# A change to a kernel

A Trainium2 kernel in Tile. Each change is traced through the code before it is run; then its result is given, and at the end why.

## The inputs

From the reference program:

~~~python
D_MODEL = 1024
BATCH = 1
SEQ = 128
DEPTH = 2
DEC_BATCH = 1
DEC_SEQ = 512
PAST_LEN = 128
GRID_W = 64
N_BRANCH = 4
BRANCH_W = 512
H_A = 8
N_A = 64
LORA_W = 64
LORA_A = 64
RWKV_GN_EPS = 64e-5
H_B = 8
NOPE = 64
ROPE = 32
VDIM = 64
Q_LORA = 256
KV_LORA = 128
ROPE_BASE = 10000.0
Q_BLOCK = 128
G_C = 4
CHUNK = 128
G_D = 4
NORM_EPS = 1e-6
IN_W = 5728
SHIFT_W = 1728
IN_SPLITS = (512, 1024, 1536, 1600, 1664, 1728, 2240, 2496, 2624, 2656, 3168, 3680, 4192, 4704, 5216)
kernel_name = 'hybrid_rwkv_mla_gmlp_fnet_diffusion_step'
~~~

The reference program's inputs, by name, type and shape:

~~~text
x_prompt: float32 [1, 128, 1024]
x_sample: float32 [1, 512, 1024]
state_rwkv_fwd: float32 [1, 2, 8, 64, 64]
state_rwkv_bwd: float32 [1, 2, 8, 64, 64]
cache_mla_ckv: float32 [1, 2, 128, 128]
cache_mla_krope: float32 [1, 2, 128, 32]
c: float32 [1, 1024]
c_ctx: float32 [1024]
norm_g: float32 [2, 1024]
w_ada: float32 [2, 1024, 3072]
b_ada: float32 [2, 3072]
w_in: float32 [2, 1024, 5728]
shift_mu: float32 [2, 1728]
rwkv_w0: float32 [2, 2, 512]
rwkv_w_up: float32 [2, 2, 64, 512]
rwkv_a0: float32 [2, 2, 512]
rwkv_a_up: float32 [2, 2, 64, 512]
rwkv_k_k: float32 [2, 512]
rwkv_k_a: float32 [2, 512]
rwkv_r_k: float32 [2, 8, 64]
rwkv_ln_g: float32 [2, 512]
rwkv_ln_b: float32 [2, 512]
mla_q_norm: float32 [2, 256]
mla_w_q_up: float32 [2, 256, 768]
mla_kv_norm: float32 [2, 128]
mla_w_kv_up: float32 [2, 128, 1024]
gmlp_ln_g: float32 [2, 512]
gmlp_ln_b: float32 [2, 512]
gmlp_w_s: float32 [2, 4, 128, 128]
gmlp_b_s: float32 [2, 4, 128]
w_branch: float32 [2, 4, 512, 1024]
w_merge: float32 [2, 1024, 4096]
b_merge: float32 [2, 4096]
w_out: float32 [2, 1024, 1024]
final_norm_g: float32 [1024]
~~~

## The kernel

This version passes the check below. Parts that the changes do not touch are left out, as marked.

~~~python
import math
from contextlib import ExitStack, contextmanager
import concourse.bass as bass
import concourse.tile as tile
from concourse import mybir
from concourse._compat import with_exitstack
F32 = mybir.dt.float32
F32R = mybir.dt.float32r
F16 = mybir.dt.float16
AF = mybir.ActivationFunctionType
ALU = mybir.AluOpType
PSUM = bass.MemoryType.PSUM
DRAM = bass.MemoryType.DRAM
AX = mybir.AxisListType
D = 1024
T = 640
TC = 128
TL = 512
L = 2
NORM_EPS = 1e-6
GN_EPS = 64e-5
RATE_A = 1.3
RATE_R = 1.03
RATE_M = 0.4
DECAY = math.exp(-0.5)
SEGS = ((0, TC, 2), (TC, TL, 8))
VEC = {}
_o = 0
for _n, _c in (("ng", 8), ("bada", 48), ("mu", 14), ("kk", 4), ("ka", 4), ("rk", 4), ("lng", 4), ("lnb", 4),
               ("qn", 2), ("kvn", 1), ("bm", 32), ("wa0", 16)):
    VEC[_n] = (_o, _c)
    _o += _c
NV = _o
C_IDENT = 0
C_BLK = 128
C_MASKG = 256
C_LMASK = 384
C_M1T = C_LMASK + 6 * 64
C_I64 = C_M1T + 64
C_SEL = C_I64 + 64
NC_ = C_SEL + 2
@with_exitstack
def trunk(ctx: ExitStack, tc: tile.TileContext, A: dict, O: dict, dbg: dict):
    nc = tc.nc
    mm = nc.tensor.matmul
    V, S_, G = nc.vector, nc.scalar, nc.gpsimd
    cst = ctx.enter_context(tc.tile_pool(name="cst", bufs=1))
    lay = ctx.enter_context(tc.tile_pool(name="lay", bufs=2))
    wp = ctx.enter_context(tc.tile_pool(name="wp", bufs=3))
    hp_ = ctx.enter_context(tc.tile_pool(name="hp", bufs=1))
    ev = ctx.enter_context(tc.tile_pool(name="ev", bufs=1))
    dr = ctx.enter_context(tc.tile_pool(name="dr", bufs=1, space=DRAM))
    xpool = ctx.enter_context(tc.tile_pool(name="xp", bufs=1))
    cur = {}
    @contextmanager
    def banks(nd, nm, ns=0, no=0):
        with ExitStack() as es:
            for key, n in (("d", nd), ("m", nm), ("s", ns), ("o", no)):
                if n:
                    cur[key] = es.enter_context(tc.tile_pool(name="p" + key, bufs=n, space=PSUM))
            yield
    def bank1():
        return cur["m"].tile([128, 512], F32, tag="m1", name="m1")
    def dense_ps():
        return cur["d"].tile([128, 512], F32, tag="d", name="dps")
    def score_ps():
        return cur["s"].tile([128, 2, 512], F32, tag="s", name="sps")
    def tmp(n=T, tag="t"):
        return ev.tile([128, T], F32, tag=tag, name=tag, bufs=5 if tag == "t" else 2)[:, :n]
    def run(g):
        while True:
            try:
                next(g)
            except StopIteration as e:
                return e.value
    def mix(main, side, rate):
        owed = 0.0
        nm = ns = 0
        for _ in main:
            owed += rate
            nm += 1
            while owed >= 1.0:
                if next(side, 7) != 7: ns += 1
                owed -= 1.0
        print("MIX", nm, ns, rate)
    con = cst.tile([128, NC_], F32, name="con")
    ident = con[:, C_IDENT:C_IDENT + 128]
    blk = con[:, C_BLK:C_BLK + 128]
# ... lines 89 to 93 left out
    ones = cst.tile([128, 128], F32, name="ones")
    G.memset(ones, 1.0)
    i16 = cst.tile([128, 64], F16, name="i16")
    smask = cst.tile([128, 256], F32, name="smask")
    G.memset(smask, 1.0)
    G.memset(smask.rearrange("p (c t) -> p c t", t=64)[:, :, 0:1], 0.0)
    rope = cst.tile([128, TL], F32, name="rope")
    fng = cst.tile([128, 8], F32, name="fng")
    cond = cst.tile([128, 8, 2], F32, name="cond")
    nc.sync.dma_start(cond, A["cond"])
    nc.sync.dma_start(con, A["consts"])
    cth = cst.tile([128, 8, 2], F32, name="cth")
    S_.activation(cth, cond, AF.Tanh, scale=0.5)
    V.scalar_tensor_tensor(cth, cth, 1.0, cond, op0=ALU.add, op1=ALU.mult)
    V.tensor_scalar_mul(cth, cth, 0.5)
    condS = cst.tile([128, 8, 4], F32R, name="condS")
    V.tensor_copy(condS[:, :, 0:2], cth)
    V.tensor_sub(condS[:, :, 2:4], cth, condS[:, :, 0:2].bitcast(F32))
    cond4 = cst.tile([128, 8, 4], F32, name="cond4")
    G.memset(cond4, 0.0)
    V.tensor_copy(cond4[:, :, 0:2], cth)
    def split(hi, lo, src, leng=None):
        S_.copy(hi, src)
        (leng or G).tensor_sub(lo, src, hi.bitcast(F32))
    def wload(src, n, leng=None):
        raw = wp.tile([128, 512], F32, tag="wr", name="wr", bufs=3)
        nc.sync.dma_start(raw[:, :n], src)
        hi = wp.tile([128, 512], F32R, tag="wh", name="wh", bufs=3)
        lo = wp.tile([128, 512], F32R, tag="wl", name="wl", bufs=3)
        split(hi[:, :n], lo[:, :n], raw[:, :n], leng)
        return hi, lo
    HALVES = (slice(0, 320), slice(320, 640))
    def dense(src, K, act, use, step=2):
        ahi, alo = act
        w = [wload(src[:, k * 128:(k + 4) * 128], 512) for k in range(0, K, 4)]
        for q in HALVES:
            ps = dense_ps()[:, :320]
            for k in range(K):
                hi, lo = w[k // 4]
                c = slice(k % 4 * 128, k % 4 * 128 + 128)
                mm(ps, hi[:, c], ahi(k)[:, q], start=(k == 0), stop=False)
                mm(ps, hi[:, c], alo(k)[:, q], start=False, stop=False)
                mm(ps, lo[:, c], ahi(k)[:, q], start=False, stop=(k == K - 1))
                if k + 1 == K:
                    use(q, ps)
                if (k + 1) % step == 0:
                    yield
    def v2(t):
        return t.rearrange("p (b n) -> p b n", b=2)
    def rsqrt(out, x, n=T):
        t = tmp(n)
        S_.activation(out, x, AF.Abs_reciprocal_sqrt)
        V.tensor_mul(t, out, out)
        V.scalar_tensor_tensor(t, t, -0.5, x, op0=ALU.mult, op1=ALU.mult)
        V.scalar_tensor_tensor(out, t, 1.5, out, op0=ALU.add, op1=ALU.mult)
    def colsum(lhs, rhs, use):
        for q in HALVES:
            ps = bank1()[:, :320]
            mm(ps, lhs, rhs[:, q], start=True, stop=True)
            use(q, ps)
    def tap(name, ap):
        if name in dbg:
            nc.sync.dma_start(dbg[name], ap)
    spill = [dr.tile([5, 128, 16, 128], F32, name=f"spill{l}") for l in range(L)]
    odr = [dr.tile([4, 4, 128, T], F32, name=f"odr{l}") for l in range(L)]
    thdr = [dr.tile([5, 128, 16, 128], F32, name=f"thdr{l}") for l in range(L)]
    zdr = [dr.tile([24, 128, T], F32, name=f"zdr{l}") for l in range(L)]
    xdr = dr.tile([8, 128, T], F32, name="xdr")
    lp = {}
    def layer_params(l):
        vec = lay.tile([128, NV], F32, tag="vec", name="vec")
        nc.sync.dma_start(vec, A["vec"][l])
        def g(n):
            o, c = VEC[n]
            return vec[:, o:o + c]
        p = {n: g(n) for n in VEC}
        d = lay.tile([128, 14 + 14 + 4 + 4 + 32 + 16], F32, tag="der", name="der")
# ... lines 171 to 178 left out
        p["mod"] = lay.tile([128, 24, 2], F32, tag="mod", name="mod")
        lp[l] = p
    def ada(l, ns, leng=None, first=None):
        p = lp[l]
        for n in ns:
            ps = bank1()
            for k in range(8):
                if first is None:
                    hi, lo = wload(A["w_ada"][l, n, k // 2, :, 512 * (k % 2):512 * (k % 2) + 512], 512, leng)
                else:
                    if k % 2 == 0:
                        raw2 = first.tile([128, 1024], F32, tag="ar", name="ar", bufs=6)
                        nc.sync.dma_start(raw2, A["w_ada"][l, n, k // 2])
                    raw = raw2[:, 512 * (k % 2):512 * (k % 2) + 512]
                    if k % 4 == 3:
                        mm(ps[0:4, :], cond4[:, k, :], raw, start=False, stop=(k == 7))
                        continue
                    hi = first.tile([128, 512], F32R, tag="ah", name="ah", bufs=5)
                    lo = first.tile([128, 512], F32R, tag="al", name="al", bufs=5)
                    if k == 6:
                        V.tensor_copy(hi, raw)
                    else:
                        S_.copy(hi, raw)
                    (G if k in (1, 4) else V).tensor_sub(lo, raw, hi.bitcast(F32))
                mm(ps[0:4, :], condS[:, k, :], hi, start=(k == 0), stop=False)
                mm(ps[0:4, :], condS[:, k, :], lo, start=False, stop=(k == 7))
                if k < 7:
                    yield
            row = tmp(512)[0:4, :]
            S_.copy(row, ps[0:4, :])
            yield
            ps = bank1()
            for q in range(4):
                mm(ps[:, 2 * q:2 * q + 2], row[:, 128 * q:128 * q + 128], sel, start=True, stop=True)
            m = p["mod"][:, 4 * n:4 * n + 4, :].rearrange("p m s -> p (m s)")
            V.tensor_add(m, ps[:, 0:8], p["bada"][:, 8 * n:8 * n + 8])
            yield
    def layer(l, xt, acc):
        p = lp[l]
        mod = p["mod"]
        h_hi = hp_.tile([128, 8, T], F32R, tag="hhi", name="hhi")
        h_lo = hp_.tile([128, 8, T], F32R, tag="hlo", name="hlo")
        s1 = lay.tile([128, 8, 2], F32, tag="s1", name="s1")
# ... lines 222 to 240 left out
        if l == 0:
            with tc.tile_pool(name="ada0", bufs=1) as ap_:
# ... lines 243 to 250 left out
        H = (lambda k: h_hi[:, k, :], lambda k: h_lo[:, k, :])
        def win(c, use):
            return dense(A["w_in"][l, c], 8, H, use)
        def copied(c, out):
            return win(c, lambda q, ps: S_.copy(out[:, q], ps))
        def shifted(c, out):
            z = tmp()
            yield from copied(c, z)
            s = tmp()
            V.tensor_add(s[:, 1:T - 1], z[:, 0:T - 2], z[:, 2:T])
            G.tensor_copy(s[:, 0:T:TC][:, 0:2], z[:, 1:T:TC][:, 0:2])
            G.tensor_copy(s[:, TC - 1:T:TL], z[:, TC - 2:T - 1:TL])
            S_.mul(z, z, p["omu"][:, c:c + 1])
            V.scalar_tensor_tensor(out, s, p["hmu"][:, c:c + 1], z, op0=ALU.mult, op1=ALU.add)
        def silu2(c, out):
            def use(q, ps):
                S_.activation(out[:, q], ps, AF.Tanh, scale=0.5)
                V.scalar_tensor_tensor(out[:, q], out[:, q], 1.0, ps, op0=ALU.add, op1=ALU.mult)
            return win(c, use)
        def to_spill(row, src):
            nc.sync.dma_start(spill[l][:, :, row, :].rearrange("c p t -> p c t"),
                              src.rearrange("p (c t) -> p c t", t=128))
        def put_o(n, kc, t):
            nc.sync.dma_start(odr[l][n, kc], t)
        def zget(i):
            t = tmp()
            nc.sync.dma_start(t, zdr[l][i])
            return t
        def low_rank(kp, src, w):
            for d in range(2):
                x2 = kp.tile([128, T], F32R, tag="x2", name="x2")
                t = tmp()[0:64, :]
                fn = (AF.Tanh, AF.Copy)[w]
                row = 64 if (d == 1 and w == 0) else 0
                for t0, n, _ in SEGS:
                    o = t[:, t0:t0 + n]
                    S_.activation(o if d == 0 else o[:, ::-1], src[row:row + 64, t0:t0 + n], fn)
                S_.copy(x2[0:64, :], t)
                V.tensor_sub(x2[64:128, :], t, x2[0:64, :].bitcast(F32))
                yield
                for hp in range(4):
                    hi, lo = wload(A["lora_up"][l, d, w, :, 128 * hp:128 * hp + 128], 128)
                    row = 8 * d + 4 * w + hp
                    th = tmp()
                    for q in HALVES:
                        ps = dense_ps()[:, :320]
                        mm(ps, hi[:, 0:128], x2[:, q], start=True, stop=False)
                        mm(ps, lo[0:64, 0:128], x2[0:64, q], start=False, stop=True)
                        S_.activation(th[:, q], ps, AF.Tanh, scale=0.5, bias=p["wah"][:, row:row + 1])
                    nc.sync.dma_start(thdr[l][:, :, row, :].rearrange("c p t -> p c t"), th.rearrange("p (c t) -> p c t", t=128))
                    yield
        def proj_rkv(kp, z13):
            def unit(c, k, sq):
                rn = tmp()
                colsum(blk, sq, lambda q, ps: V.tensor_scalar_max(sq[:, q], ps, 1e-24))
                rsqrt(rn, sq)
                kh = kp.tile([128, T], F32, tag="kh", name="kh", bufs=1)
                V.scalar_tensor_tensor(kh, k, p["kkn"][:, c:c + 1], rn, op0=ALU.mult, op1=ALU.mult)
                to_spill(12 + c, kh)
            z = kp.tile([128, T], F32, tag="lr", name="wd")
            yield from shifted(12, z)
            yield
            late = None
            rows = seq(low_rank(kp, z, 0), low_rank(kp, z13, 1))
            for c in (4, 5, 6, 7, 0, 1, 2, 3, 8, 9, 10, 11):
                z = kp.tile([128, T], F32, tag="k", name="rkv")
                yield from shifted(c, z)
                to_spill(c, z)
                for _ in range(2):
                    if next(rows, 1) is None:
                        yield
                if late is not None:
                    unit(*late)
                    late = None
                if 4 <= c < 8:
                    sq = kp.tile([128, T], F32, tag="sq", name="sq", bufs=1)
                    S_.activation(sq, z, AF.Square, scale=p["kk"][:, c - 4:c - 3])
                    late = (c - 4, z, sq)
                yield
        def fill():
            for base, c0 in ((16, 29), (20, 37), (12, 25), (4, 33), (8, 41), (0, 17)):
                for c in range(4):
                    z = tmp(tag="f")
                    if c0 in (25, 29):
                        yield from win(c0 + c, lambda q, ps: S_.activation(z[:, q], ps, AF.Gelu_apprx_tanh))
                    elif c0 == 37:
                        yield from copied(c0 + c, z)
                    else:
                        yield from silu2(c0 + c, z)
                    nc.sync.dma_start(zdr[l][base + c], z)
                    yield
        def attention(z13, heads_begin):
            with tc.tile_pool(name=f"at{l}", bufs=1) as ap_, tc.tile_pool(name=f"a2{l}", bufs=2) as a2:
                z = z13
                yield from shifted(13, z)
                nc.sync.dma_start(O["krope"][l], z[64:96, 0:TC])
                xa = xpool.tile([128, 8, T], F32, tag="x", name="xa")
                att = xa[:, 0:4, :]
                kr = xa[:, 6:8, :].rearrange("p a t -> p (a t)")[:, 0:768]
                nc.sync.dma_start(kr[64:96, T:768], A["ckrope"][l])
                S_.copy(kr[64:96, 0:TC], z[64:96, 0:TC])
                rt = tmp(TL)
                V.tensor_mul(rt[64:96, :], z[96:128, TC:T], rope[96:128, :])
                V.tensor_mul(kr[64:96, TC:T], z[64:96, TC:T], rope[64:96, :])
                V.tensor_add(kr[64:96, TC:T], kr[64:96, TC:T], rt[64:96, :])
                kt_hi = [ap_.tile([96, 768], F32R, name=f"kthi{j}") for j in range(2)]
                kt_lo = [ap_.tile([96, 768], F32R, name=f"ktlo{j}") for j in range(2)]
                for j in range(2):
                    S_.copy(kt_hi[j][64:96, :], kr[64:96, :])
                    V.tensor_sub(kt_lo[j][64:96, :], kr[64:96, :], kt_hi[j][64:96, :].bitcast(F32))
                yield
                def normed(cs, gain, n):
                    raw = xa[:, 4:6, :]
                    sq = tmp()
                    for i, c in enumerate(cs):
                        yield from copied(c, raw[:, i, :])
                        s2 = sq if i == 0 else tmp()
                        S_.activation(s2, raw[:, i, :], AF.Square)
                        if i:
                            V.tensor_add(sq, sq, s2)
                        yield
                    colsum(ones, sq, lambda q, ps: V.tensor_scalar(sq[:, q], ps, 1.0 / n, NORM_EPS, op0=ALU.mult, op1=ALU.add))
                    rs = tmp()
                    rsqrt(rs, sq)
                    for i in range(len(cs)):
                        V.scalar_tensor_tensor(raw[:, i, :], raw[:, i, :], gain[:, i:i + 1], rs, op0=ALU.mult, op1=ALU.mult)
                    return raw
                ck = yield from normed((14,), p["kvn"], 128)
                nc.sync.dma_start(O["ckv"][l], ck[:, 0, 0:TC])
                cc = tmp(TC)
                nc.sync.dma_start(cc, A["cckv"][l])
                ck_hi = ap_.tile([128, 768], F32R, name="ckhi")
                ck_lo = ap_.tile([128, 768], F32R, name="cklo")
                split(ck_hi[:, 0:T], ck_lo[:, 0:T], ck[:, 0, :], V)
                split(ck_hi[:, T:768], ck_lo[:, T:768], cc, V)
                q = yield from normed((15, 16), p["qn"], 256)
                q_hi = ap_.tile([128, 2, T], F32R, name="qhi")
                q_lo = ap_.tile([128, 2, T], F32R, name="qlo")
                for i in range(2):
                    split(q_hi[:, i, :], q_lo[:, i, :], q[:, i, :], V)
                def values(vhalf):
                    v_hi = a2.tile([128, 6, 256], F32R, tag="vhi", name="vhi", bufs=1)
                    v_lo = a2.tile([128, 6, 256], F32R, tag="vlo", name="vlo", bufs=1)
                    wv_hi, wv_lo = wload(A["w_v"][l, :, 256 * vhalf:256 * vhalf + 256], 256, V)
                    for tt in range(6):
                        ps = bank1()[:, 0:256]
                        c_h, c_l = ck_hi[:, 128 * tt:128 * tt + 128], ck_lo[:, 128 * tt:128 * tt + 128]
                        mm(ps, c_h, wv_hi[:, 0:256], start=True, stop=False)
                        mm(ps, c_h, wv_lo[:, 0:256], start=False, stop=False)
                        mm(ps, c_l, wv_hi[:, 0:256], start=False, stop=True)
                        S_.copy(v_hi[:, tt, :], ps)
                        V.tensor_sub(v_lo[:, tt, :], ps, v_hi[:, tt, :].bitcast(F32))
                    return v_hi, v_lo
                scale = 96.0 ** -0.5
                def keys(pr):
                    wk_hi, wk_lo = wload(A["w_k"][l, pr], 128, V)
                    for i in range(2):
                        q = slice(i * 384, i * 384 + 384)
                        ps = bank1()[:, :384]
                        mm(ps, wk_hi[:, 0:128], ck_hi[:, q], start=True, stop=False)
                        mm(ps, wk_hi[:, 0:128], ck_lo[:, q], start=False, stop=False)
                        mm(ps, wk_lo[:, 0:128], ck_hi[:, q], start=False, stop=True)
                        for j in range(2):
                            src, dh = ps[64 * j:64 * j + 64, :], kt_hi[j][0:64, q]
                            S_.copy(dh, src)
                            V.tensor_sub(kt_lo[j][0:64, q], src, dh.bitcast(F32))
                def queries(hd):
                    wq_hi, wq_lo = wload(A["w_q"][l, hd], 256, V)
                    qf = tmp()[0:96, :]
                    rt = tmp(TL)
                    for i, q in enumerate(HALVES):
                        ps = bank1()[:, :320]
                        for k in range(2):
                            w1, w2 = wq_hi[:, 128 * k:128 * k + 128], wq_lo[:, 128 * k:128 * k + 128]
                            mm(ps, w1, q_hi[:, k, q], start=(k == 0), stop=False)
                            mm(ps, w1, q_lo[:, k, q], start=False, stop=False)
                            mm(ps, w2, q_hi[:, k, q], start=False, stop=(k == 1))
                        S_.copy(qf[0:64, q], ps[0:64, :])
                        if i == 0:
                            S_.copy(qf[64:96, 0:TC], ps[64:96, 0:TC])
                        a, o = ((TC, 0), (0, 192))[i]
                        V.tensor_mul(rt[64:96, o:o + 320 - a], ps[96:128, a:], rope[96:128, o:o + 320 - a])
                        V.tensor_mul(qf[64:96, TC + o:TC + o + 320 - a], ps[64:96, a:], rope[64:96, o:o + 320 - a])
                    V.tensor_add(qf[64:96, TC:T], qf[64:96, TC:T], rt[64:96, :])
                    qh_hi = a2.tile([96, T], F32R, tag="qh", name="qhh")
                    qh_lo = a2.tile([96, T], F32R, tag="ql", name="qhl")
                    split(qh_hi, qh_lo, qf, V)
                    return qh_hi, qh_lo
                def scores(j, qh, b):
                    k0, kn = (0, TC) if b == 0 else (TC, T)
                    ps = score_ps()
                    hn = kn if b == 0 else 320
# ... lines 443 to 447 left out
                    st = a2.tile([128, 4], F32, tag="st", name="st", bufs=4)
                    V.tensor_reduce(st[:, 0:1], sv, axis=AX.XY, op=ALU.max)
                    V.tensor_scalar_mul(st[:, 1:2], st[:, 0:1], -scale)
                    pe = a2.tile([128, T], F32, tag="pe", name="pe", bufs=8) if b else a2.tile([128, TC], F32, tag="pc", name="pc")
# ... lines 452 to 456 left out
                def weighted(pn, vv, pr, j, kt, o):
                    n = 1 if kt == 0 else 4
                    tp = bank1()
                    for b in range(n):
                        src = pn[0][:, 0:128] if kt == 0 else pn[1 + b][:, 128 * (kt - 1):128 * kt]
                        nc.tensor.transpose(tp[:, 128 * b:128 * b + 128], src, ident)
                    ph = a2.tile([128, 512], F32R, tag="ph", name="ph")
                    pl = a2.tile([128, 512], F32R, tag="pl", name="pl")
                    w = 128 * n
                    S_.copy(ph[:, 0:w], tp[:, 0:w])
                    V.tensor_sub(pl[:, 0:w], tp[:, 0:w], ph[:, 0:w].bitcast(F32))
                    vc0 = 128 * (pr % 2)
                    vh, vl = (t[:, kt, vc0:vc0 + 128] for t in vv)
                    if kt == 0:
                        oc = bank1()
                    out = oc[:, 0:TC] if kt == 0 else o
                    first, last = kt < 2, kt in (0, 5)
                    mm(out, vh, ph[:, 0:w], start=first, stop=False)
                    mm(out, vl, ph[:, 0:w], start=False, stop=False)
                    mm(out, vh, pl[:, 0:w], start=False, stop=last)
                    if last:
                        r = slice(64 * j, 64 * j + 64)
                        S_.copy(att[r, pr, 0:TC] if kt == 0 else att[r, pr, TC:T], out[r, :])
                prev = None
                yield
                heads_begin()
                vals = None
                for hd in range(9):
                    pr, j = hd // 2, hd % 2
                    if hd < 8:
                        if j == 0:
                            keys(pr)
                        qh = queries(hd)
                        if hd == 0:
                            vals = values(0)
                    pn = []
                    if prev is not None:
                        o = cur["o"].tile([128, 512], F32, tag="o", name="ops")
                    for b in range(6):
                        if hd < 8 and b < 5:
                            pn.append(scores(j, qh, b))
                        if prev is not None:
                            weighted(*prev, b, o)
                        yield
                    if hd == 4:
                        vals = values(1)
                    prev = (pn, vals, pr, j)
                tap(f"att{l}", att)
                for c in range(4):
                    sg = tmp()
                    yield from silu2(21 + c, sg)
                    V.scalar_tensor_tensor(sg, sg, 0.5, att[:, c, :], op0=ALU.mult, op1=ALU.mult)
                    put_o(1, c, sg)
                    yield
        def recurrence(y):
            with tc.tile_pool(name=f"rw{l}", bufs=1) as rw:
                units = [(u, j) for u in range(4) for j in range(2)]
                HALF = (slice(0, 64), slice(64, 128))
                def t1k(name, shape=(128, 4, 64), dt=F32):
                    return rw.tile(list(shape), dt, tag="t1", name=name, bufs=10)
                def t2k(name, shape):
                    return rw.tile([128] + list(shape), F32, tag="t2", name=name, bufs=2)
                def t05(name):
                    return rw.tile([128, 4, 64], F16, tag="th", name=name, bufs=3)
                def keep(name, shape, dt=F32):
                    return rw.tile([128] + list(shape), dt, tag="k" + name, name=name, bufs=3)
                def b3(ps):
                    return ps[:, 0:256].rearrange("p (a t) -> p a t", t=64)
                def bc(ap, n):
                    return ap[:, None, :].to_broadcast([128, n, ap.shape[-1]])
                def intra(seg, i, d):
                    t0, n, nch = SEGS[seg]
                    c0 = t0 // 64
                    ch = c0 + (i if d == 0 else nch - 1 - i)
                    first = i < nch // 2
                    if i % 2 == 0:
                        rk = rw.tile([128, 16, 128], F32, tag="rk", name="rk", bufs=3)
                        nc.sync.dma_start(rk, spill[l][ch // 2])
                        th = rw.tile([128, 8, 128], F32, tag="thl", name="thl", bufs=3)
# ... lines 536 to 538 left out
                    def inp(kind):
                        a = rk[:, 4 * kind:4 * kind + 4, 64 * (ch % 2):64 * (ch % 2) + 64]
                        return a if d == 0 else a[:, :, ::-1]
# ... lines 542 to 549 left out
                    P = rw.tile([128, 4, 65], F32, tag="P", name="P", bufs=2)
# ... lines 551 to 553 left out
                    IP = t1k("IP")
                    S_.activation(IP, L3, AF.Exp, scale=-1.0)
                    PC = keep("PC", (4,))
# ... lines 557 to 562 left out
                    Ks = rw.tile([128, 4, 3, 64], F32, tag="Ks", name="Ks", bufs=2)
# ... lines 564 to 578 left out
                    ZZ = keep("ZZ", (4, 2, 64))
# ... lines 580 to 582 left out
                    GK = keep("GK", (2, 4, 64))
                    GR = keep("GR", (2, 4, 64))
# ... lines 585 to 594 left out
                    A16 = rw.tile([128, 4, 64], F16, tag="A16", name="A16", bufs=3)
# ... lines 596 to 601 left out
                    KT = keep("KT", (4, 2, 64))
# ... lines 603 to 607 left out
                    XZ = t1k("XZ", (128, 2, 4, 64), F16)
# ... lines 609 to 617 left out
                    for lev in range(1, 6):
# ... lines 619 to 626 left out
                        for u, j in units:
                            rr = HALF[j]
                            mm(ps[rr, 64 * u:64 * u + 64], XZ[rr, 1, u, :], T1[rr, u, :], start=True, stop=True)
                            mm(ps[rr, 256 + 64 * u:256 + 64 * u + 64], T1[rr, u, :], XZ[rr, 1, u, :], start=True, stop=True)
                        old = XZ
                        XZ = t1k("XZ", (128, 2, 4, 64), F16) if lev < 5 else t2k("XZf", (2, 4, 64))
# ... lines 633 to 637 left out
                    for u, j in units:
                        rr = HALF[j]
                        mm(ps[rr, 64 * u:64 * u + 64], GK[rr, j, u, :], XZ[rr, 0, u, :], start=True, stop=True)
                    V.tensor_add(Dm, Dm, b3(ps))
                    yield
                    ps = bank1()
                    for u, j in units:
                        rr = HALF[j]
                        mm(ps[rr, 64 * u:64 * u + 64], Dm[rr, u, :], XZ[rr, 1, u, :], start=True, stop=True)
                    Z1 = keep("Z1", (4, 64))
                    V.tensor_add(Z1, XZ[:, 1], b3(ps))
                    for j in range(2):
                        G.tensor_copy(GK[HALF[j], j], Qs[HALF[j], :, 0, :])
                    return Qs, ZZ, GK, GR, Z1, KT, PC, ch, first
                def chain(it, d, St):
                    Qs, ZZ, GK, GR, Z1, KT, PC, ch, first = it
                    V.tensor_copy(ZZ[0:64, :, 0, :], St[0:64])
                    S_.copy(ZZ[64:128, :, 1, :], St[64:128])
                    ps = bank1()
                    for u, j in units:
                        mm(ps[HALF[j], 64 * u:64 * u + 64], GK[:, j, u, :], ZZ[:, u, j, :], start=True, stop=True)
                    R = t1k("R")
                    S_.copy(R, b3(ps))
                    yield
                    ps = bank1()
                    for u, j in units:
                        rr = HALF[j]
                        mm(ps[rr, 64 * u:64 * u + 64], Z1[rr, u, :], R[rr, u, :], start=True, stop=True)
                    V.tensor_copy(ZZ[0:64, :, 0, :], b3(ps)[0:64])
                    S_.copy(ZZ[64:128, :, 1, :], b3(ps)[64:128])
                    yield
                    ps = bank1()
                    for u, j in units:
                        mm(ps[HALF[j], 64 * u:64 * u + 64], KT[:, u, j, :], ZZ[:, u, j, :], start=True, stop=True)
                    Sn = rw.tile([128, 4, 64], F32, tag="S", name="S", bufs=4)
                    V.tensor_add(Sn, St, b3(ps))
                    V.tensor_mul(Sn, Sn, PC[:, :, None].to_broadcast([128, 4, 64]))
                    yield
                    ps = bank1()
                    for u, j in units:
                        rr = HALF[j]
                        mm(ps[rr, 64 * u:64 * u + 64], St[rr, u, :], Qs[rr, u, 1, :], start=(u == 0), stop=False, skip_group_check=True)
                    for u, j in units:
                        mm(ps[HALF[j], 64 * u:64 * u + 64], ZZ[:, u, j, :], GR[:, j, u, :], start=False, stop=(u == 3), skip_group_check=True)
                    dst = y[:, :, 64 * ch:64 * ch + 64]
                    if d == 1:
                        dst = dst[:, :, ::-1]
                    if first:
                        S_.copy(dst, b3(ps))
                    else:
                        V.tensor_add(dst, dst, b3(ps))
                    return Sn
                pair = {}
                jobs = [(s_, i, d) for s_ in range(2) for i in range(SEGS[s_][2]) for d in range(2)]
                state, done, active, chains = {}, {}, [], []
                order = list(jobs)
                nact, since = 3, 99
                while order or active or chains or jobs:
                    if jobs and len(active) < nact and since >= 8:
                        jb = jobs.pop(0)
                        active.append((jb, intra(*jb)))
                        since = 0
                    since += 1
                    if order and len(chains) < 2 and order[0] in done and not any(c[0][0] == order[0][0] and c[0][2] == order[0][2] for c in chains):
                        s_, i, d = jb = order.pop(0)
                        if i == 0:
                            t = rw.tile([128, 4, 64], F32, tag="S", name="S0", bufs=4)
                            if s_ == 0:
                                G.memset(t, 0.0)
                            else:
                                nc.sync.dma_start(t, A["state"][l, :, 4 * d:4 * d + 4, :])
                            state[s_, d] = t
                        chains.append((jb, chain(done.pop(jb), d, state[s_, d])))
                    for lst in (chains, active):
                        for e in list(lst):
                            try:
                                next(e[1])
                            except StopIteration as ex:
                                lst.remove(e)
                                s_, i, d = e[0]
                                if lst is active:
                                    done[e[0]] = ex.value
                                else:
# ... lines 721 to 724 left out
        def gmlp():
            with tc.tile_pool(name=f"cd{l}", bufs=1) as c1, tc.tile_pool(name=f"ce{l}", bufs=2) as c2:
                vg = c1.tile([128, 4, T], F32, name="vg")
                for c in range(4):
                    nc.sync.dma_start(vg[:, c, :], zdr[l][16 + c])
                gg = c1.tile([128, 2, 512], F32, name="gg")
                nc.sync.dma_start(gg, A["gmlp_ln"][l].partition_broadcast(128))
                bs = c1.tile([128, 4, 128], F32, name="bs")
                nc.sync.dma_start(bs, A["gmlp_bs"][l].partition_broadcast(128))
                ws = c1.tile([128, 4, 128], F32, name="ws")
                nc.sync.dma_start(ws, A["gmlp_ws"][l])
                mx = c1.tile([128, 4, T], F32, name="mx")
                st = c1.tile([128, 5, 2], F32, name="st")
                vt = c1.tile([128, 5, 512], F32, name="vt")
                for tt in range(5):
# ... lines 740 to 742 left out
                    bst = c2.tile([128, 6], F32, tag="bst", name="bst")
# ... lines 744 to 747 left out
                rs = c1.tile([128, 5], F32, name="rs")
                x5 = c1.tile([128, 5], F32, name="x5")
# ... lines 750 to 769 left out
        def fourier():
            with tc.tile_pool(name=f"fd{l}", bufs=1) as c1, tc.tile_pool(name=f"fe{l}", bufs=2) as c2:
                NF = 256 + 4 * 258 + 4 * 256 + 66 + 64
                ft_hi = c1.tile([128, NF], F32R, name="fthi")
                ft_lo = c1.tile([128, NF], F32R, name="ftlo")
# ... lines 775 to 781 left out
                for g in range(4):
                    fz = zget(20 + g)
                    f_hi = c1.tile([128, T], F32R, tag="fh", name="fh")
                    f_lo = c1.tile([128, T], F32R, tag="fl", name="fl")
                    split(f_hi, f_lo, fz, V)
                    yield
                    ab_hi = c1.tile([128, 5, 256], F32R, tag="abh", name="abh")
                    ab_lo = c1.tile([128, 5, 256], F32R, tag="abl", name="abl")
# ... lines 790 to 799 left out
                    def pos(tts, oe, ne, od, nd):
# ... lines 801 to 809 left out
                        e = c2.tile([128, 258], F32, tag="e", name="e")
# ... lines 811 to 823 left out
        def rec_out(y):
            with tc.tile_pool(name=f"gn{l}", bufs=2) as gp:
                for c in range(4):
                    rv = gp.tile([128, 5, T], F32, tag="rv", name="rv")
# ... lines 828 to 854 left out
        def load_o(m1, n):
            hi, lo = [], []
            for c in range(4):
                of = tmp(tag="f")
                nc.sync.dma_start(of, odr[l][n, c])
                tap(f"o{n}_{l}_{c}", of)
                a = m1.tile([128, T], F32R, tag="ob", name="ohi", bufs=12)
                b = m1.tile([128, T], F32R, tag="ob", name="olo", bufs=12)
                split(a, b, of)
                hi.append(a)
                lo.append(b)
            return (lambda k: hi[k]), (lambda k: lo[k])
        def merge(m1, mg, n, first):
            o = load_o(m1, n)
            for m in range(8):
                gt = tmp(tag="f")
                bias = p["bmh"][:, 4 * m + n:4 * m + n + 1]
                yield from dense(A["w_merge"][l, m, n], 8, H, lambda q, ps: S_.activation(gt[:, q], ps, AF.Tanh, scale=0.5, bias=bias))
                to = mg[:, m, :] if first else gt
                yield from dense(A["w_branch"][l, n, m], 4, o, lambda q, ps: V.scalar_tensor_tensor(
                    to[:, q], gt[:, q], 1.0, ps, op0=ALU.add, op1=ALU.mult))
                if not first:
                    V.tensor_add(mg[:, m, :], mg[:, m, :], gt)
                yield
        def seq(*gs):
            for g in gs:
                for _ in g:
                    yield
        def attention_psum():
            psum_l.close()
            psum_l.enter_context(banks(2, 3, 1, 1))
        fl = fill()
        with tc.tile_pool(name=f"kk{l}", bufs=2) as kp:
            z13 = kp.tile([128, T], F32, tag="lr", name="z13")
            rkv = proj_rkv(kp, z13)
            psum_l.close()
            psum_l.enter_context(banks(4, 4))
            gate = ada(l, (4, 5))
            side = seq(gate, rkv, fl)
            mix(attention(z13, attention_psum), side, RATE_A)
            for _ in seq(gate, rkv):
                pass
        psum_l.close()
        psum_l.enter_context(banks(4, 4))
        y = xpool.tile([128, 8, T], F32, tag="x", name="yk")[:, 0:4, :]
        mix(recurrence(y), fl, RATE_R)
        run(fl)
        tap(f"y{l}", y)
        if l + 1 < L:
            layer_params(l + 1)
        with tc.tile_pool(name=f"mg{l}", bufs=1) as m1:
            mg = m1.tile([128, 8, T], F32, name="mg")
            nxt = ada(l + 1, range(4), V) if l + 1 < L else iter(())
            for n, side in ((1, gmlp()), (2, fourier()), (3, rec_out(y)), (0, nxt)):
                mix(merge(m1, mg, n, n == 1), side, RATE_M)
                for _ in side:
                    pass
            tap(f"mg{l}", mg)
            gh = lay.tile([128, 8, 2], F32, tag="gh", name="gh")
            V.tensor_scalar_mul(gh, mod[:, 16:24, :], 0.5)
            mh = hp_.tile([128, 8, T], F32R, tag="hhi", name="mh")
            ml = hp_.tile([128, 8, T], F32R, tag="hlo", name="ml")
            for k in range(8):
                split(mh[:, k, :], ml[:, k, :], mg[:, k, :], V)
            xn = xpool.tile([128, 8, T], F32, tag="x", name="xn")
            acc = xpool.tile([128, T], F32, tag="acc", name="acc")
# ... lines 921 to 923 left out
                def update(q, ps):
                    for sg, a, b in ((0, 0, TC), (1, TC, 320)) if q.start == 0 else ((1, 320, T),):
                        V.scalar_tensor_tensor(xn[:, m, a:b], ps[:, a - q.start:b - q.start], gh[:, m, sg:sg + 1], xo[:, a:b],
                                               op0=ALU.mult, op1=ALU.add)
# ... lines 928 to 932 left out
    def square_acc(acc, x, first):
        if first:
            S_.activation(acc, x, AF.Square)
        else:
            sq = tmp()
            S_.activation(sq, x, AF.Square)
            V.tensor_add(acc, acc, sq)
    psum_l = ctx.enter_context(ExitStack())
    psum_l.enter_context(banks(4, 4))
    layer_params(0)
    xt = xpool.tile([128, 8, T], F32, tag="x", name="xt")
    acc = xpool.tile([128, T], F32, tag="acc", name="acc0")
# ... lines 945 to 961 left out
def _layout(i):
    import numpy as np
    f = np.float32
    def colvec(a, n):
        return np.ascontiguousarray(np.asarray(a).reshape(n, 128).T)
    def ktile(w, m):
        K, M = w.shape
        return np.ascontiguousarray(w.reshape(K // 128, 128, M // m, m).transpose(2, 1, 0, 3).reshape(M // m, 128, K // 128 * m))
# ... lines 970 to 975 left out
    nm = ["r", "k", "v", "wdf", "wdb", "ad", "ga", "qd", "kvd", "kr", "gb", "u", "vc", "gc", "f", "gd"]
# ... lines 977 to 988 left out
    a["w_q"] = np.stack([ktile(i["mla_w_q_up"][l][:, qc], 128) for l in range(L)])
    kc = np.concatenate([hd * 128 + np.arange(64) for hd in range(8)])
    a["w_k"] = np.stack([ktile(i["mla_w_kv_up"][l][:, kc], 128) for l in range(L)])
# ... lines 992 to 1004 left out
        def put(n, val):
            o, k = VEC[n]
            vec[l, :, o:o + k] = val
# ... lines 1008 to 1028 left out
    con[:, C_MASKG:C_MASKG + 128] = np.tile(np.concatenate([strict, incl], 1), (2, 1))
    for lv in range(6):
        b = 1 << lv
        m = (s[:, None] // b == s[None] // b + 1) & (s[:, None] // (2 * b) == s[None] // (2 * b))
        con[:, C_LMASK + 64 * lv:C_LMASK + 64 * lv + 64] = np.tile(m, (2, 1))
        if lv == 0:
            con[:, C_M1T:C_M1T + 64] = np.tile(m.T, (2, 1))
    con[:, C_I64:C_I64 + 64] = np.tile(np.eye(64), (2, 1))
    con[0:4, C_SEL:C_SEL + 2] = np.tile(np.eye(2), (2, 1))
    a["consts"] = con
    row = np.repeat(np.arange(TL // 64, dtype=f), 64)
    col = np.tile(np.arange(64, dtype=f), TL // 64)
# ... lines 1041 to 1048 left out
    def trig(fn, t, fr, n, sc):
        return fn(2 * np.pi * ((t[:, None] * fr[None]) % n) / n) * sc
# ... lines 1051 to 1061 left out
_OUTS = {"y": (8, 128, T), "state": (L, 128, 8, 64), "ckv": (L, 128, TC), "krope": (L, 32, TC)}
def build(arrays, dbg=None):
    import concourse.bacc as bacc
    from concourse import mybir as mb
    nc = bacc.Bacc("TRN2", target_bir_lowering=False, num_devices=1)
    A = {k: nc.dram_tensor(f"in_{k}", v.shape, mb.dt.from_np(v.dtype), kind="ExternalInput").ap() for k, v in arrays.items()}
    O = {k: nc.dram_tensor(f"out_{k}", s, F32, kind="ExternalOutput").ap() for k, s in _OUTS.items()}
    Dg = {k: nc.dram_tensor(f"dbg_{k}", s, F32, kind="ExternalOutput").ap() for k, s in (dbg or {}).items()}
    with tile.TileContext(nc) as tc:
        trunk(tc, A, O, Dg)
    return nc
def _finish(y, state, ckv, krope):
    import numpy as np
    y = y.reshape(D, T).T
    st = state.reshape(L, 2, 64, 2, 4, 64).transpose(3, 0, 4, 1, 5, 2).reshape(2, 1, L, 8, 64, 64)
    outs = (y[:TC][None], y[TC:][None], st[0], st[1], ckv.transpose(0, 2, 1)[None], krope.transpose(0, 2, 1)[None])
    return tuple(np.ascontiguousarray(o) for o in outs)
def kernel(**inputs):
    import numpy as np
    from concourse.bass_utils import run_bass_kernel_spmd
    arrays = _layout({k: np.asarray(v) for k, v in inputs.items()})
    nc = build(arrays)
    r = run_bass_kernel_spmd(nc, [{f"in_{k}": v for k, v in arrays.items()}], core_ids=[0])
    g = r.results[0]
    return _finish(g["out_y"], g["out_state"], g["out_ckv"], g["out_krope"])
~~~

## The check

Each version is built for the chip and then run in the instruction-level simulator with its race detector on. The run must end, and the outputs must be finite and agree with the reference within bounds. A version can fail by a data race, a semaphore race, a deadlock, NaN or inf, wrong values, a read of memory that it has not written, or a refusal by the build. The simulator fills memory that was never written with NaN and refuses most reads of bytes that still belong to an earlier tile. Tile gives a tile its slot at its first write; tiles of one tag take their slots in the order in which the code first writes them, while other ready work may be reordered; a deadlock over slots is found when the kernel is built. The race detector takes semaphore waits and drains, with what follows from them, as order. Queue order serves between TensorE's matmuls and transposes, except in the row-tile case below; on another engine it does not order a compute instruction's write after an earlier compute instruction's read, whatever the distance. It also counts as data races, when nothing orders them, two engines on one PSUM bank and 32-partition quadrant, reads included; two matmuls from different row tiles of one tiling mode into one bank and quadrant; and two Pool instructions in which different Q7 cores both read or both write the same 16 partitions, the cores being counted from each operand's start partition. A wait on an engine's compute instruction covers its earlier compute instructions. Most reads of SBUF or PSUM bytes last written under another tensor's name are refused, padding included.

## Change 1, to the kernel above

~~~diff
--- before.py
+++ after.py
@@ -19,9 +19,11 @@
 L = 2
 NORM_EPS = 1e-6
 GN_EPS = 64e-5
-RATE_A = 1.3
-RATE_R = 1.03
+RATE_A = 1.5
+RATE_R = 1.0
 RATE_M = 0.4
+NACT = 3
+STAG = 8
 DECAY = math.exp(-0.5)
 SEGS = ((0, TC, 2), (TC, TL, 8))
 VEC = {}
@@ -647,7 +649,7 @@
                     Z1 = keep("Z1", (4, 64))
                     V.tensor_add(Z1, XZ[:, 1], b3(ps))
                     for j in range(2):
-                        G.tensor_copy(GK[HALF[j], j], Qs[HALF[j], :, 0, :])
+                        S_.copy(GK[HALF[j], j], Qs[HALF[j], :, 0, :])
                     return Qs, ZZ, GK, GR, Z1, KT, PC, ch, first
                 def chain(it, d, St):
                     Qs, ZZ, GK, GR, Z1, KT, PC, ch, first = it
@@ -691,9 +693,9 @@
                 jobs = [(s_, i, d) for s_ in range(2) for i in range(SEGS[s_][2]) for d in range(2)]
                 state, done, active, chains = {}, {}, [], []
                 order = list(jobs)
-                nact, since = 3, 99
+                nact, since = NACT, 99
                 while order or active or chains or jobs:
-                    if jobs and len(active) < nact and since >= 8:
+                    if jobs and len(active) < nact and since >= STAG:
                         jb = jobs.pop(0)
                         active.append((jb, intra(*jb)))
                         since = 0
~~~

### Trace

1. The diff, hunk by hunk.
   - Constants: `RATE_A` goes 1.3 to 1.5 and `RATE_R` 1.03 to 1.0; `NACT = 3` and `STAG = 8` are new. No buffer, tag or shape is touched directly; the interleaving of generators changes.
   - End of `intra`: `G.tensor_copy(GK[HALF[j], j], Qs[HALF[j], :, 0, :])` becomes `S_.copy(...)`. It touches GK (tag `kGK`, 3 slots) and Qs, both in SBUF.
   - Job loop: `nact` and the stagger read `NACT` and `STAG`, with the same values 3 and 8.

2. Names. `NACT` and `STAG` are module-level, and no printed line inside `trunk` rebinds them. `nact, since = NACT, 99` gives 3 and 99, and `since >= STAG` is `since >= 8`. This hunk changes no behaviour.

3. The copy, operand legality. `GK = keep("GK", (2, 4, 64))` has shape [128, 2, 4, 64], F32. `GK[HALF[j], j]` is 64 partitions × 4 × 64, starting at partition 0 or 64. `Qs[HALF[j], :, 0, :]` is also 64 × 4 × 64, if Qs has the units on axis 1, as `Qs[rr, u, 1, :]` in `chain` indicates. Source and destination start at the same partition. The Trainium skill's SBUF page lets ScalarE read and write SBUF, so the engine change is legal. Qs's allocation is in a left-out line.

4. The copy, ordering. Is GK still being read when ScalarE overwrites it? The last earlier reader is `mm(ps..., GK[rr, j, u, :], XZ[rr, 0, u, :])`, whose PSUM is consumed by `V.tensor_add(Dm, Dm, b3(ps))`. The write in partitions 0-63, j = 0 overlaps those reads. Tile records the WAR between TensorE and whichever engine writes and emits the wait; the write is an ordinary traced instruction outside any critical section. The later reader is `chain`: `mm(..., GK[:, j, u, :], ZZ[:, u, j, :])`, a RAW that Tile waits on.
   The move to ScalarE also removes a two-instruction Pool sequence; the two copies use disjoint partition halves, so they have no overlap with each other. Values are plain F32 copies either way. A Copy activation is a filler function, in every table set by the ScalarE page.

5. `RATE_A` = 1.5. `mix` runs `owed += rate`, then drains with `next(side, 7)`. Trips: 1.5 gives one step, 0.5 left; 2.0 gives two steps; 1.5 again gives one. Before: 1.3 one, 1.6 one, 1.9 one, 2.2 two. So `side = seq(gate, rkv, fl)` runs about 15% further during attention. An exhausted side returns 7, so nothing raises.

6. Is a producer order broken? `z13` is written by `yield from shifted(13, z)` in attention, and is read by `low_rank(kp, z13, 1)` in `proj_rkv`. The write must be issued first, or `z13` is read unwritten. `shifted(13)` with step 2 and K = 8 yields 4 per half, so 8 yields, then its closing ops run on the 9th resume. By then the side has taken about 12 steps. `gate` comes first: `ada(l, (4, 5))` yields 7 + 1 + 1 = 9 per n, 18 in all. Then come `shifted(12)` with 8 yields, and further steps before rows of `low_rank(z, 0)`, let alone `z13`. At 12 steps the side is inside `gate`; closed with wide margin.

7. PSUM pools switch in `heads_begin`: `psum_l.close()` then `banks(2, 3, 1, 1)`. A side generator suspended holding a tile would use a closed pool. Which suspensions hold one? `dense` holds `ps` across its yields when (k+1) % 2 == 0, for k = 1, 3, 5; `ada` holds `ps` across yields for k < 7. So the phase at the switch matters, and the rate changes it.

8. Main yields before `heads_begin`: shifted 8, one more after kt, normed((14,)) 8 + 1, normed((15,16)) 2 × 9 = 18, then the `yield` before `heads_begin()`: 8 + 1 + 9 + 18 + 1 = 37.
   With 1.5, side steps taken are floor(55.5) = 55. With 1.3: floor(48.1) = 48.

9. Side position at 55: 18 `gate`, leaving 37 in `rkv`. `shifted(12)` 8, own `yield` 1 → 9, leaving 28. Each of the first ten c: 8 yields of `shifted`, then two `next(rows, 1)`, each returning None and so yielding, then a final yield: 11. Two trips are 22, leaving 6: the sixth yield of the third `shifted` (c = 6), where the second half has k = 3 done and `ps` is open. In the passing code at 48: 30 − 9 = 21, minus 11 is 10: a row yield of c = 5, where no `ps` is held (`low_rank` yields after its activations).

10. Check step 9's dense yields: for each q, k = 1, 3, 5, 7 yield, and `use` precedes the k = 7 yield. Yields 1-4 are half one, 5-8 half two. Yield 6 is k = 3 of half two, with `ps` started and k = 4..7 outstanding. After the switch, `mm(ps, ..., start=False)` writes a `d` tile of a closed pool. Suspicion open: bytes of a bank reused while this group is unfinished?

11. Bank of the held tile. The pool opened by `banks(4, 4)` puts one bank per slot. Allocations of `d` before the switch: attention 2 + 2 + 4 = 8; side 2 (c = 12), 4 (c = 4, 5), 6 (three `hp` units, the first row step being the `x2` one), 2 for c = 6. Total 22; the held one is the last, started after side yield 52. With slots in turn it is index 21, slot 1. If the pool takes the same base, the new pool's two `d` banks contain it, and the next `dense_ps` writer is the side itself, after `use` on this group. Main meanwhile needs only m, s and o banks. Tile's release depends on all accessors, so a successor waits for the late matmuls; those need only `w`, already written, so no cycle appears even if an `m` tile meets that bank, as ready work may be reordered.

12. The same situation at the later switch. Main has 37 + 54 + 36 = 127 yields. Side before `fl`: 18 + 9 + 12 × 9 + 20 = 155. At 1.3, 165 steps leave `fl` at 10, one past its nine-yield unit: a group open across `psum_l.close()` in the code that passes. So the builder does accept a tile carried over a close. At 1.5, 190 steps leave 35 = 3 × 9 + 8, the yield after `use`: closed.

13. Slots. The `wh`/`wl` tags have 3 slots, and main plus side can want 4. Loads A1, A2, B1, B2: B2 waits for A1's readers, which need only A1 and A2, written earlier; any interleaving points to earlier tiles. Tag `t`: main holds `sq`, side one `z`; 5 slots suffice.

14. `RATE_R` = 1.0 by itself leaves more of `fill` to `run(fl)`, which still precedes `gmlp`, `fourier` and `rec_out`, the readers of `zdr`. No order is lost.

15. Weighing. Nothing certain fails. The riskiest access is the open group of step 9, closed by release on all accessors and by `w` being loaded before `for q in HALVES`; the copy's engine change is closed by Tile's tracking. Forecast: the version should pass, with residual doubt over the pool switch.

Verdict before the run: it passes the check (chance of passing: 77 in 100).

### Result

The version deadlocked.

~~~text
DeadlockException: Deadlock detected!
Tile wh_3709 (needed by I-3711, InstTensorCopy from kernel.py::118) is waiting for a slot of tag 'wh' (without tag= or offset=, a tile's tag is its name) of pool 'wp' (bufs=3); all of that tag's slots are held by wh_3682, wh_3688, wh_3703.
Tile wr_3862 (needed by I-3863, InstDMACopy from kernel.py::122) is waiting for a slot of tag 'wr' (without tag= or offset=, a tile's tag is its name) of pool 'wp' (bufs=3); all of that tag's slots are held by wr_3707, wr_3813, wr_3819.
Tile dps_3759 (needed by I-3760, InstMatmult from kernel.py::136) is waiting for a slot of tag 'd' of pool 'pd' (bufs=2); all of that tag's slots are held by dps_3692, dps_3713.
If the tiles on a line above must be live at the same time, raise bufs= for their tag or give some of them another tag.
  line 1085, in kernel: nc = build(arrays)
  line 1072, in build: with tile.TileContext(nc) as tc:
~~~

## Trying a fix

Main's first tail `silu2` loads `wh_3682`, `wh_3688` and opens `dps_3692`. The side's tenth `shifted` of the `rkv` loop then takes `wh_3703`; its `wh_3709` is the fourth live tile in three slots, so `dps_3713` cannot finish. Main's pair is read until its second half, whose bank comes after `dps_3759` in tag `d`. At 1.5, side steps 138 to 141 precede main's yield 95, so `z` of tag `t` is first written before `sg`, likely why `dps_3692` stays undrained. `wr_3707` waits for I-3711, hence the `wr_3862` line. `RATE_A = 1.5` set this phase; step 13 forgot the second half. A repair needs four slots of both `wh` and `wl`. Attention's printed tiles nearly fill SBUF, so `wr`, read at once by `split`, gives up two.

~~~diff
--- before.py
+++ after.py
@@ -119,8 +119,8 @@
         (leng or G).tensor_sub(lo, src, hi.bitcast(F32))
     def wload(src, n, leng=None):
-        raw = wp.tile([128, 512], F32, tag="wr", name="wr", bufs=3)
+        raw = wp.tile([128, 512], F32, tag="wr", name="wr", bufs=1)
         nc.sync.dma_start(raw[:, :n], src)
-        hi = wp.tile([128, 512], F32R, tag="wh", name="wh", bufs=3)
-        lo = wp.tile([128, 512], F32R, tag="wl", name="wl", bufs=3)
+        hi = wp.tile([128, 512], F32R, tag="wh", name="wh", bufs=4)
+        lo = wp.tile([128, 512], F32R, tag="wl", name="wl", bufs=4)
         split(hi[:, :n], lo[:, :n], raw[:, :n], leng)
         return hi, lo
~~~

Two open `dense` streams hold at most four `wh`, four `wl` and two `d` tiles, so each slot wait points to work earlier in the code. `wr` is live only from its DMA to its split, so one slot suffices, at the price of prefetch. The pool stays at nine 2 KiB slots, so space is unchanged. Doubt remains over `wr` users in left-out lines, and over the bank carried across a pool switch. Chance of passing: 85 in 100.

The patched version passed the check.

The pass confirms that four `wh` and `wl` slots cure the deadlock; the patched version was not run on a chip. It keeps the rates and the `S_.copy`, and gives up the overlap of raw loads through `wr`; that hunk was not tested alone. Two corrections: "tenth `shifted`" is the eleventh, c = 10, since 110 of the loop's side steps precede it; "needs four slots" is too strong, as not interleaving the tail would also do.

## Why change 1 failed

Slot waits are safe if, for every one of them, all that frees the slot comes earlier in the code. Where live tiles outnumber slots, the outcome rests on the order of first writes within each tag, a rule that the check states. Before the change that order protected these lines: at 1.3, the side is three yields into a `shifted` when main's tail loads, so the side has both its pieces and asks for its second half before main does.

On a chip. The build stops while the instructions are being ordered, so no program exists and nothing reaches a chip.

The trace in hindsight. Step 13 failed: "B2 waits for A1's readers, which need only A1 and A2, written earlier; any interleaving points to earlier tiles." Those readers include A's second half, whose `ps = dense_ps()` is allocated later, after the other stream's second half. The step counted slots of `t` but not the order of first writes, and never followed `wh`, `d` and `t` together. Step 12 counted 127 main yields for the whole of attention but did not stop at 91, where the tail starts with two `d` slots; `for q in HALVES` and the rate of 1.5 show the rest.

At 1.3, 91 main yields give 118 side steps, a phase that protected the first tail overlap; later ones were not recounted. The patched version does not rest on such a phase: two streams with two pieces each fit in four slots.

Step 11's remark that no cycle appears concerned only the pool switch and does not reach the tail. Its "started after side yield 52" is one short: 49 yields precede the `shifted` of c = 6 and its first half takes four, which gives 53; nothing else in that step depends on it.

To carry over. When a change alters the rate at which two generators interleave, recount every stretch where both take slots of the same tag, unless the slots cover all that both can hold at once, and follow release through all the tags involved together: weights read by both halves stay held until the second half has its PSUM slot and its matmuls have read them.
